# A change to a kernel

A Trainium2 kernel in raw Bass. Each change is traced through the code before it is run; then its result is given, and at the end why.

## The inputs

From the reference program:

~~~python
D_MODEL = 1024
BATCH = 1
SEQ = 512
DEPTH = 1
MEM_LEN = 256
RET_HEADS = 4
RET_HEAD_DIM = 128
RET_WIDTH = RET_HEADS * RET_HEAD_DIM
DIFF_HEADS = 4
DIFF_HALF_DIM = 64
DIFF_V_DIM = 2 * DIFF_HALF_DIM
DIFF_WIDTH = DIFF_HEADS * DIFF_V_DIM
MIX_WIDTH = RET_WIDTH + DIFF_WIDTH
IN_COLS = 4 * RET_WIDTH + 3 * DIFF_WIDTH
MEM_HEADS = 4
MEM_HEAD_DIM = D_MODEL // MEM_HEADS
D_FF = 2816
CHUNK = 128
Q_BLOCK = 128
EPS = 1e-6
NEG_BIG = -1e30
NEG_INF = -1e30
BIG = 1e30
NSA_HEADS = 16
NSA_GROUPS = 4
NSA_HPG = NSA_HEADS // NSA_GROUPS
NSA_DH = 64
NSA_SCALE = NSA_DH ** -0.5
CMP_BLOCK = 32
CMP_STRIDE = 16
CMP_HIDDEN = 128
SEL_BLOCK = 64
SEL_TOPK = 16
N_LOCAL_FORCED = 2
WINDOW = 512
SEL_QBLOCK = 32
WIN_QBLOCK = 128
ML_HEADS = 4
ML_DH = 128
ML_CHUNK = 64
CONV_WIDTH = 4
MEM_DH = 128
MEM_SCALE = MEM_DH ** -0.5
D_FF_2 = -(-8 * D_MODEL // (3 * 256)) * 256
N_BRANCH = 3
NSA_Q = NSA_HEADS * NSA_DH
NSA_KV = NSA_GROUPS * NSA_DH
ML_W = ML_HEADS * ML_DH
def setup_inputs(seed=0):
    out = dict(first_inputs(seed))
    for name, value in second_inputs(seed + 1).items():
        if name != "x":
            out[name + "_2"] = value
    return out
def setup_inputs(seed=0):
    import zlib
    import numpy as np
    out = dict(_drawn_inputs(seed))
    spreads = {}
    factors = {'norm_ffn1': 3.304,
     'ret_norm': 5.545,
     'diff_q_norm': 4.184,
     'diff_k_norm': 4.155,
     'diff_norm': 3.497,
     'norm_mem_q': 8.0,
     'norm_mem_kv': 8.0,
     'mem_q_norm': 8.0,
     'mem_k_norm': 8.0,
     'norm_ffn2': 6.054,
     'cmp_pe_k_2': 64.0,
     'ml_conv_b_2': 28.545,
     'g_mem_2': 5.377,
     'cmp_w1_k_2': 5.018,
     'cmp_w2_k_2': 5.064,
     'cmp_pe_v_2': 8.0,
     'ml_head_g_2': 8.0}
    for name, (base, spread) in spreads.items():
        noise = np.random.default_rng([zlib.crc32(name.encode()), seed]).standard_normal(out[name].shape)
        drawn = base * np.exp(spread * noise) if base else spread * noise
        out[name] = __import__('jax').numpy.asarray(drawn.astype(out[name].dtype))
    for name, factor in factors.items():
        out[name] = (out[name] * factor).astype(out[name].dtype)
    return out
~~~

## The kernel

This version passes the check below. Parts that the changes do not touch are left out, as marked.

~~~python
from contextlib import ExitStack, contextmanager
import numpy as np
import concourse.bass as bass
from concourse import mybir
F32 = mybir.dt.float32
F32R = mybir.dt.float32r
ACT = mybir.ActivationFunctionType
ALU = mybir.AluOpType
AX = mybir.AxisListType
P = 128
D = 1024
T = 512
M = 256
KD = D // P
TT = T // P
MT = M // P
FF = 2816
KF = FF // P
EPS = 1e-6
NEG = -1e30
HEADS = 4
CMP_L, CMP_S, CMP_N = 32, 16, 31
# ... lines 23 to 26 left out
RING = 4
# ... lines 28 to 31 left out
C_MQ, C_MK = 92, 94
# ... lines 33 to 37 left out
NPAR = C_PE + CMP_L
K_ID, K_ONE, K_BLK = 0, 128, 256
# ... lines 40 to 43 left out
K_CADD = 1536
# ... lines 45 to 59 left out
MIX = dict(products=36, splits=36, highs=36, free0=8, free1=8, free2=7, free3=2, free4=25, free5=25, free6=17, free7=9,
           strips=4, decays=4, scores=48, stats=17, spreads=16, sqs=16, rcp=16, rinv=16, normed=16, negmax=16, exps=32,
           dve=71, probs=16, turned=16, outs=8, gated=3, cats=4, hhis=KD, hlos=KD, plows=3, xs=8, squares=8, sums=8,
# ... lines 63 to 65 left out
KV1 = dict(products=16, pieces=2, free0=2, free1=2, free2=2, free3=2, free4=1, free5=1, free6=1, free7=1, sqs=1, rcp=1, rinv=1,
           turned=1, dve=2)
MEMA = dict(products=16, splits=16, highs=16, free0=4, free1=4, free2=4, free4=4, free5=4, free6=8, free7=4, stats=4,
            spreads=4, sqs=4, rcp=4, rinv=4, normed=4, scores=8, negmax=8, dve=20, probs=8, turned=8, outs=8, hhis=KD,
            hlos=KD, plows=3, xs=8, squares=8, sums=8, cleared=1)
NJ = 32
CMP = dict(products=4, splits=4, highs=4, free0=2, free1=2, dve=2, acts=2, stats=2, free3=2, turned=2, free6=2)
NP = NJ // 2
NSA = dict(products=4, splits=4, highs=4, free0=1, free1=1, free2=1, free3=1 + NP, heads=1, twins=1,
           scores=8 + NJ, free4=4 + NP, free5=4 + NP, cmps=4, exps=4 + NJ,
           dve=20 + NJ, probs=4 + NJ, turned=4 + NJ, free6=4 + NP, outs=2, free7=2)
GATES = dict(outs=1, free7=1, gates=1, acts=5, free2=1, dve=4, stats=2, free3=2, turned=1, free6=1)
SPREAD = dict(scores=8, free4=4, free5=4)
ML = dict(products=4, splits=4, highs=4, free0=2, free1=1, free2=1, heads=1, dve=15, convs=2, exps=4, scores=4, free4=2,
          free5=2, outs=1, turned=1, free6=1, free7=1, sqs=1, stats=1, free3=1, rcp=1, rinv=1, cats=1)
MEM2 = dict(products=3, splits=1, highs=1, free0=1, free1=1, free2=1, scores=4, free4=2, free5=2, negmax=4, exps=4,
            dve=4, probs=4, turned=4, free6=4, outs=1, free7=1)
# ... lines 83 to 89 stand in the diff
    (KF // 2, FFN_UP, [8] * 4), (1, FFN_DOWN, [k for k in CHUNKS for _ in range(KD)]),
]
def slots_used(panels):
    return panels if panels <= SLOTS else RING
def slot_loads(events):
# ... lines 95 to 97 left out
class Counts:
    def __init__(self):
        self.base = {**{f"free{b}": 1 for b in range(8)}, "cats": 1, "xs": 1}
        self.turn, self.events = None, {}
    def at(self, name, more=0):
        value = self.base.get(name, 0) + more
        if self.turn is not None and self.events.get(name, 0):
            value = self.turn * self.events[name] + value
        return value
    def past(self, events, turns=1):
        for name, k in events.items():
            self.base[name] = self.base.get(name, 0) + k * turns
        for slot, k in slot_loads(events):
            self.base[f"loads{slot}"] = self.base.get(f"loads{slot}", 0) + k * turns
# ... lines 112 to 119 left out
def build(nc, xT, memT, mem2T, par, con, tab, headtab, w8, w7, w4, gatew, cmpw1, cmpw2, outT):
    with ExitStack() as ctx:
# ... lines 122 to 127 left out
        bank = [ctx.enter_context(nc.psum_tensor(f"bank{b}", [P, 512], F32)) for b in range(8)]
        x = sb("x", KD, T)
        hhi, hlo = sbr("hhi", KD, T), sbr("hlo", KD, T)
        hid = sb("hid", KF, T)
# ... lines 132 to 138 left out
        params = sb("params", NPAR)
# ... lines 140 to 145 left out
        rinv = sb("rinv", T)
# ... lines 147 to 186 left out
        km = big8[:, 4:8, :]
        vm = memh[:, :, :].rearrange("p k m -> p (k m)").rearrange("p (t c) -> p t c", t=MT)
        gqk = lanes[:, 48:50]
# ... lines 190 to 193 left out
        ident, ones, blocks64 = consts[:, K_ID:K_ID + P], consts[:, K_ONE:K_ONE + P], consts[:, K_BLK:K_BLK + P]
        negmax, esum = lanes[:, 0:2], lanes[:, 4:8]
        negmax4, maxs4, vsum = lanes[:, 0:4], lanes[:, 20:24], lanes[:, 24:40]
        ms, root_ms = hp[:, 0:8], hp[:, 8:16]
# ... lines 198 to 217 left out
        products = sem("panel_products")
        stats = sem("sums_over_partitions")
        scores = sem("scores_made")
        turned = sem("probs_turned")
        outs = sem("attention_out")
        gates_made = sem("gates_made")
        rcp = sem("reciprocal_mean_square")
# ... lines 225 to 230 left out
        xs = sem("x_tiles")
# ... lines 232 to 237 left out
        dves = sem("vector_steps")
        rinvs = sem("inverse_rms")
        squares = sem("squares")
        sqs = sem("head_squares")
# ... lines 242 to 253 left out
        def _(sp):
            n = Counts()
            panel = {8: 0, 7: 0, 4: 0}
            source = {8: w8, 7: w7, 4: w4}
            before = RING
            for phase, (turns, events, ktiles) in enumerate(STREAM):
                c = slots_used(len(ktiles))
                per = {k: ktiles.count(k) for k in set(ktiles)}
                first = 0
# ... lines 263 to 269 stand in the diff
                            part = src[6 * h + w:6 * h + w + 2].rearrange("b p k c -> p b (k c)")
                            dst = slot[p % RING][:, 4 * h:4 * h + 4, :].rearrange("p (b k) c -> p b (k c)", b=2)
                            sp.dma_start(dst, part).then_inc(loaded[p % RING], 16)
                    before = RING
                    n.past(events)
                    continue
                if events is MEMA:
                    for p in range(16):
                        sp.wait_ge(products, n.at("products", p + 1 - RING))
                        src = w8[panel[8] + (6 * (p // 2) + 2 + p % 2 if p < 8 else 16 + p)]
                        sp.dma_start(slot[p % RING][:, :, :], src).then_inc(loaded[p % RING], 16)
                    panel[8] += 32
                    before = RING
                    n.past(events)
                    continue
                if events is MIX:
                    at = panel[8]
                    for p in range(36):
                        sp.wait_ge(products, n.at("products", p + 1 - RING))
                        dst, i, d = slot[p % RING][:, :, :], (p - 8) // 5, (p - 8) % 5
# ... lines 290 to 299 left out
                        sp.dma_start(dst, src).then_inc(loaded[p % RING], 16)
# ... lines 301 to 322 left out
            for k in range(KD):
                sp.wait_ge(xs, done + k + 1)
# ... lines 325 to 327 left out
        def _(pool):
# ... lines 329 to 335 left out
            def add_square(k, parity, width=T):
                pool.wait_ge(squares, n.at("squares", k + 1))
                pool.wait_ge(sums, n.at("sums", k))
                pool.tensor_tensor(ssum[:, 0:width], ssum[:, 0:width], sq[:, parity, 0:width],
                                   ALU.add).then_inc(sums, 1)
# ... lines 341 to 345 left out
            def split(nth, j, product=None, kt=KD, load=1):
                if product != "act":
                    pool.wait_ge(loaded[j], 16 * n.at(f"loads{j}", load))
                    pool.wait_ge(products, n.at("products", product))
                w, (high, low) = slot[j][:, 0:kt, :], (parts[nth % 2][:, c, 0:kt, :] for c in range(2))
                if product != "act":
                    pool.tensor_tensor(high, w, nought.unsqueeze(2).to_broadcast([P, KD, P]), ALU.add).then_inc(highs, 1)
                pool.wait_ge(highs, n.at("highs", nth + 1))
                pool.tensor_tensor(low, w, high.bitcast(F32), ALU.subtract).then_inc(splits, 1)
# ... lines 355 to 364 left out
            def ffn(memory=False):
# ... lines 366 to 375 left out
                for q in range(DOWN):
                    if q == 2:
                        cleared_before_turns()
                    split(q, q % RING, "act", CHUNKS[q // KD])
# ... lines 380 to 384 left out
            def out_product(events):
                cleared_before_turns()
                for q in range(KD):
                    split(q, q % RING, "act")
                    if q >= 2:
                        add_square(q - 2, q % 2)
                for k in range(KD - 2, KD):
                    add_square(k, k % 2)
                n.past(events)
            sum_tiles(0)
            n.past(SQUARES)
# ... lines 396 to 404 stand in the diff
            clear_sum(0)
            pool.wait_ge(cleared, n.at("cleared", 1))
            for p in range(30, 36):
                split(p, p % RING, "act")
                add_square(p - 30, p % 2)
            for k in range(KD - 2, KD):
# ... lines 411 to 418 stand in the diff
                                   ALU.subtract).then_inc(plows, 1)
            clear_sum(0)
            pool.wait_ge(cleared, n.at("cleared", 1))
            for p in range(10, 16):
                split(p, p % RING, "act")
# ... lines 424 to 426 left out
            n.past(MEMA)
# ... lines 428 to 433 left out
            for j in range(4):
                split(j, j, j - 1 if j >= 2 else 0)
# ... lines 436 to 458 left out
        def _(pe):
            n = Counts()
            def panel(j, out, moving, stationary_tokens=False, k0=0, ks_=KD, start=True, stop=True, load=1):
                pe.wait_ge(loaded[j], 16 * n.at(f"loads{j}", load))
# ... lines 463 to 499 left out
            def emptied(b, more=0):
                pe.wait_ge(free[b], n.at(f"free{b}", more))
# ... lines 502 to 531 left out
            def out_product(events):
                for m in range(KD):
                    if "xs" in events and m >= 2:
                        pe.wait_ge(xs, n.at("xs", m - 1))
# ... lines 536 to 547 left out
            def turn_probs(k, tile, source, p):
                pe.wait_ge(probs, n.at("probs", p))
                emptied(6, k)
                for b in range(tile):
                    mm = pe.transpose(bank[6][:, b * P:(b + 1) * P], source[:, b * P:(b + 1) * P], ident)
                mm.then_inc(turned, 1)
# ... lines 554 to 566 left out
            norm()
            n.past(NORM)
            ffn(True)
            def memory_pass(p):
                q, at = p % 4, 2 * (p // 4)
# ... lines 572 to 577 stand in the diff
                    out = bank[at + t][:, :].rearrange("p (a c) -> p a c", a=4)
                    for j in range(2):
                        k = 2 * q + j
# ... lines 581 to 603 stand in the diff
                pe.wait_ge(splits, n.at("splits", p + 1))
                for t in range(TT):
                    tokens = slice(t * P, (t + 1) * P)
                    out = bank[banks[t]][:, :].rearrange("p (h c) -> p h c", h=HEADS)
                    if q == 0:
# ... lines 609 to 624 left out
            def dense(p, a, b):
                out, (high, low) = bank[(p - 8) % 3][:, :], (parts[p % 2][:, c, :, :] for c in range(2))
                if a == 0:
                    pe.wait_ge(splits, n.at("splits", p + 1))
                    if p >= 31:
                        pe.wait_ge(xs, n.at("xs", p - 30))
# ... lines 631 to 638 left out
            def column_sums(v, matrix=ones[:, 0:1]):
                w = matrix.shape[1]
                pe.wait_ge(sqs, n.at("sqs", v + 1))
# ... lines 642 to 647 left out
            def spread(v, w=1):
                pe.wait_ge(rinvs, n.at("rinv", v + 1))
# ... lines 650 to 677 left out
            def turn_row(i, row):
# ... lines 679 to 682 left out
                mm.then_inc(turned, 1)
# ... lines 684 to 805 left out
            last_tile(28, 7, 1)
            late(29, 0, 6, True)
            last_tile(29, 7, 1)
            last_tile(28, 3, 2).then_inc(products, 1)
            last_tile(29, 3, 2).then_inc(products, 1)
# ... lines 811 to 818 stand in the diff
                if a == 0:
                    pe.wait_ge(splits, n.at("splits", p + 1))
                    if p >= 10:
                        pe.wait_ge(xs, n.at("xs", p - 9))
                    else:
# ... lines 824 to 834 left out
            def query_sums(h):
                pe.wait_ge(sqs, n.at("sqs", h + 1))
# ... lines 837 to 851 left out
            def turn_pair(h, pair):
# ... lines 853 to 858 left out
                mm.then_inc(turned, 1)
# ... lines 860 to 976 left out
            mm.then_inc(turned, 1)
# ... lines 978 to 1003 left out
            mm.then_inc(turned, 1)
# ... lines 1005 to 1081 left out
            def normed_sum():
                pe.wait_ge(sqs, n.at("sqs"))
                stat(-1, ones, sqh[:, 0, :])
            def mlstm_turn(tails):
# ... lines 1086 to 1109 left out
                mm.then_inc(turned, 1)
# ... lines 1111 to 1151 left out
        def _(act):
            n = Counts()
            act.dma_start(params[:, :], par).then_inc(params_loaded, 16)
# ... lines 1155 to 1160 left out
            def square(k, parity, source, first=False):
                if not (first and k < 2):
                    act.wait_ge(sums, n.at("sums", k - 1))
                act.activation(sq[:, parity, 0:source.shape[1]], source, ACT.Square).then_inc(squares, 1)
            def root(k):
                act.wait_ge(rcp, n.at("rcp", k + 1))
                act.activation(rinv[:, :], var[:, :], ACT.Sqrt).then_inc(rinvs, 1)
            def head_square(k, half, source, read):
                act.wait_ge(stats, n.at("stats", read))
                act.activation(sqh[:, half, 0:source.shape[1]], source, ACT.Square).then_inc(sqs, 1)
            def copy(out, source, b, scale=1.0):
                act.activation(out, source, ACT.Copy, scale=scale).then_inc(free[b], 1)
            def high_part(nth, j, product, load=1, kt=KD):
                act.wait_ge(loaded[j], 16 * n.at(f"loads{j}", load))
                if product is not None:
                    act.wait_ge(products, n.at("products", product))
                act.activation(parts[nth % 2][:, 0, 0:kt, :], slot[j][:, 0:kt, :], ACT.Copy).then_inc(highs, 1)
            def out_product(source, written, count, events, square_of):
# ... lines 1179 to 1181 left out
                for k in range(KD):
                    act.activation(hhi[:, k, :], source[:, k, :], ACT.Copy).then_inc(hhis, 1)
# ... lines 1184 to 1189 left out
            def x_square(k):
                act.wait_ge(xs, n.at("xs", k + 1))
# ... lines 1192 to 1196 left out
            def norm(ffn=False):
# ... lines 1198 to 1201 left out
                for k in range(KD):
                    act.wait_ge(h32s, n.at("h32s", k + 1))
                    act.activation(hhi[:, k, :], h32[:, k, :], ACT.Copy).then_inc(hhis, 1)
                n.past(NORM)
            def ffn_up():
                for part in EARLY:
# ... lines 1208 to 1222 left out
                    for k in part[1]:
                        act.activation(stores[0][0][:, k, :], hid[:, k, :], ACT.Copy).then_inc(hhis, 1)
# ... lines 1225 to 1231 left out
            def ffn_down(square_of, memory=False):
                def hidden_highs(c, since=0, until=None):
                    k0 = sum(CHUNKS[:c])
                    for k in range(since, until or CHUNKS[c]):
                        act.activation(stores[c % 2][0][:, k, :], hid[:, k0 + k, :], ACT.Copy).then_inc(hhis, 1)
# ... lines 1237 to 1265 left out
            def exponential(k, width):
                act.wait_ge(negmaxs, n.at("negmax", k + 1))
                act.activation(ex[:, k % 3, 0:width], sc[:, k % 2, 0:width], ACT.Exp, bias=negmax[:, k % 2:k % 2 + 1],
                               accum_out=esum[:, k % 3:k % 3 + 1]).then_inc(exps, 1)
            def place_turned(k, i, blocks):
                act.wait_ge(turned, n.at("turned", k + 1))
                copy(PT[:, 0:blocks, i * P:(i + 1) * P],
                     bank[6][:, 0:blocks * P].rearrange("p (a b) -> p a b", a=blocks), 6)
            act.wait_ge(x_loaded, 16)
            for k in range(KD):
                square(k, k % 2, x[:, k, :], first=True)
            n.past(SQUARES)
# ... lines 1278 to 1307 stand in the diff
                act.activation(sqh[:, v % 2, :], bank[b][:, :], ACT.Square).then_inc(sqs, 1)
                copy(out, bank[b][:, :], b, gain)
            def head_root(v, w=1):
                act.wait_ge(rcp, n.at("rcp", v + 1))
                if w == 2:
                    act.activation(rinv[:, :].rearrange("p (a b) -> p a b", b=64),
                                   ms[:, 0:8].unsqueeze(2).to_broadcast([P, 8, 64]), ACT.Sqrt).then_inc(rinvs, 1)
                else:
                    act.activation(root_ms[:, 0:4], ms[:, 0:4], ACT.Sqrt).then_inc(rinvs, 1)
            def row_exponentials(i, row):
                act.wait_ge(negmaxs, n.at("negmax", 4 * i + row + 1))
                for m in range(2):
                    a, width = 2 * (row % 2) + m, (row + 1) * P
                    act.activation(exm[a][:, 0:width], scm[a][:, 0:width], ACT.Exp, bias=negmax4[:, a:a + 1],
                                   accum_out=esum[:, a:a + 1]).then_inc(exps, 1)
# ... lines 1323 to 1326 left out
            def high_tile(k):
                act.activation(hhi[:, k, :], hid[:, k, :], ACT.Copy).then_inc(hhis, 1)
# ... lines 1329 to 1396 left out
            head_squares(NORM_R[i], 7, hid[:, i, :], params[:, C_RET:C_RET + 1])
# ... lines 1398 to 1401 left out
            high_tile(3)
            for p in range(30, 36):
                high_part(p, p % RING, p - 1, load=1 + p // RING)
                x_square(p - 30)
            for k in range(KD - 2, KD):
# ... lines 1407 to 1412 stand in the diff
                    act.wait_ge(products, n.at("products", p + 1))
                    if c == 0 and h >= 1:
                        act.wait_ge(stats, n.at("stats", h))
                    made = act.activation(sqh[:, c, :], bank[c][:, :], ACT.Square)
                    if c == 1:
                        made.then_inc(sqs, 1)
                    copy((qs, ks)[h % 2][:, c, :], bank[c][:, :], c, gqk[:, c:c + 1])
                    dense_high(p + 2, 2)
                head_root(h)
            def memory_exponentials(h, pair):
                act.wait_ge(negmaxs, n.at("negmax", 2 * h + pair + 1))
                for s in range(2):
                    a = 2 * pair + s
                    made = act.activation(exm[a][:, 0:M], bank[4 + pair][:, s * M:(s + 1) * M], ACT.Exp,
                                          bias=negmax4[:, a:a + 1], accum_out=esum[:, a:a + 1])
                made.then_inc(free[4 + pair], 1)
            def place_pair(h, pair):
                act.wait_ge(turned, n.at("turned", 2 * h + pair + 1))
                copy(PT[:, 2 * (h % 2):2 * (h % 2) + 2, pair * M:(pair + 1) * M],
                     bank[6][:, :].rearrange("p (j n) -> p j n", j=MT), 6)
# ... lines 1433 to 1450 left out
            for c in range(2):
                act.wait_ge(outs, n.at("outs", 7 + c))
                act.activation(hhi[:, 6 + c, :], bank[(7, 2)[c]][:, :], ACT.Copy).then_inc(hhis, 1)
# ... lines 1454 to 1465 left out
            for k in range(KD):
                act.wait_ge(xs, n.at("xs", k + 1))
# ... lines 1468 to 1478 left out
            act.activation(lf[:, 3, :, :], lf[:, 3, :, :], ACT.Exp, scale=-1.0).then_inc(acts, 1)
# ... lines 1480 to 1487 left out
            act.activation(rows[0:4, 3, :], rows[0:4, 2, :], ACT.Exp, scale=-1.0).then_inc(acts, 1)
# ... lines 1489 to 1493 left out
            act.activation(pebias[:, 0:1], bank[3][:, bias_at:bias_at + 1], ACT.Copy).then_inc(acts, 1)
            act.wait_ge(acts, n.at("acts", 1))
            act.activation(hidk, bank[3][:, 0:all_n], ACT.Silu, bias=pebias[:, 0:1]).then_inc(free[3], 1)
            act.wait_ge(turned, n.at("turned", 1))
            act.activation(pebias[:, 1:2], bank[6][:, bias_at:bias_at + 1], ACT.Copy).then_inc(acts, 1)
# ... lines 1499 to 1508 left out
            with n.turns(act, GROUPS, NSA) as i:
# ... lines 1510 to 1518 left out
                def place_compressed(s):
                    act.wait_ge(turned, n.at("turned", s + 1))
# ... lines 1521 to 1533 left out
                for p in range(NP + 2):
                    if p >= 2:
                        for odd in range(2):
                            k, row, b = 2 * (p - 2) + odd, (p - 2) % 4, (6, 3)[odd]
                            act.wait_ge(turned, n.at("turned", 4 + k + 1))
                            copy(PTs[odd][:, 0:row + 1, row * P:(row + 1) * P],
                                 bank[b][:, 0:(row + 1) * P].rearrange("p (a b) -> p a b", a=row + 1), b)
                    if p < NP:
                        for k in (2 * p, 2 * p + 1):
                            b, width = 4 + k % 2, (p % 4 + 1) * P
                            act.wait_ge(free[b], n.at(f"free{b}", 4 + p + 1))
                            act.activation(exs[k % 4][:, 0:width], scs[k % 4][:, 0:width], ACT.Exp,
                                           bias=least[:, k % 4:k % 4 + 1], scale=-1.0,
                                           accum_out=esum[:, k % 4:k % 4 + 1]).then_inc(exps, 1)
# ... lines 1548 to 1560 left out
            with n.turns(act, HEADS, ML):
# ... lines 1562 to 1575 left out
                act.wait_ge(turned, n.at("turned", 1))
# ... lines 1577 to 1609 left out
            for k in range(KD):
                act.wait_ge(xs, n.at("xs", k + 1))
# ... lines 1612 to 1619 left out
        def _(dve):
            n = Counts()
            def reciprocal_mean(k, r, scale, eps, width=T):
                dve.wait_ge(stats, n.at("stats", k + 1))
                dve.tensor_scalar(var[:, 0:width], bank[3][:, 0:width], scale, eps, ALU.mult, ALU.add).then_inc(free[3], 1)
                dve.wait_ge(free[3], n.at("free3", k + 1))
                dve.reciprocal(var[:, 0:width], var[:, 0:width]).then_inc(rcp, 1)
                dve.wait_ge(rinvs, n.at("rinv", r + 1))
            def scaled(out, source, gain, width=T):
                return dve.scalar_tensor_tensor(out, source, gain, rinv[:, 0:width], ALU.mult, ALU.mult)
            def apply_norm(g):
                for k in range(KD + 2):
                    if k < KD:
                        scaled(h32[:, k, :], x[:, k, :], params[:, g + k:g + k + 1]).then_inc(h32s, 1)
# ... lines 1634 to 1649 left out
            def ffn_up():
                done = 0
                for turns, early in EARLY:
                    with n.turns(dve, turns, FFN_UP) as i:
                        for u in range(2):
                            dve.wait_ge(free[0], n.at("free0", u + 1))
                            dve.wait_ge(products, n.at("products", 2 * u + 2))
                            dve.tensor_tensor(tile(hid, i * 2 + (2 * done + u)), silu[:, u, :], bank[1][:, :],
                                              ALU.mult).then_inc(free[1], 1)
# ... lines 1659 to 1667 left out
            def ffn_down(memory_gain=None, into_x=True):
# ... lines 1669 to 1674 left out
                if into_x:
                    for m in range(KD):
                        dve.wait_ge(products, n.at("products", DOWN - KD + m + 1))
                        dve.scalar_tensor_tensor(x[:, m, :], bank[m][:, :], 0.5, x[:, m, :],
                                                 ALU.mult, ALU.add).then_inc(free[m], 1)
# ... lines 1680 to 1685 left out
            def out_x():
                n.past(CLEAR)
                low_parts(hid)
                for k in range(KD):
                    dve.wait_ge(products, n.at("products", k + 1))
                    dve.tensor_tensor(x[:, k, :], bank[k % 2][:, :], x[:, k, :], ALU.add).then_inc(xs, 1)
                n.past(OUT_X)
            def masked_scores(k, width, mask, b_more=0, s_more=0):
# ... lines 1694 to 1696 left out
                dve.tensor_tensor_reduce(sc[:, k % 2, 0:width], bank[b][:, 0:width], mask, 1.0, -3e38,
                                         ALU.add, ALU.max, maxs[:, k % 2:k % 2 + 1]).then_inc(free[b], 1)
                dve.wait_ge(free[b], n.at(f"free{b}", b_more + k // 2 + 1))
                dve.tensor_scalar(negmax[:, k % 2:k % 2 + 1], maxs[:, k % 2:k % 2 + 1], -1.0, None,
                                  ALU.mult).then_inc(negmaxs, 1)
            def normalise(k, width, gate=None, d_more=0, e_more=0, buffers=(ex[:, 0, :], ex[:, 1, :], ex[:, 2, :])):
# ... lines 1703 to 1705 left out
                dve.reciprocal(r, total).then_inc(dves, 1)
                dve.wait_ge(dves, n.at("dve", d_more + k + 1))
                e = buffers[k % len(buffers)][:, 0:width]
                if gate is None:
                    dve.tensor_scalar(e, e, r, None, ALU.mult).then_inc(probs, 1)
                else:
                    dve.tensor_scalar(e, e, r, gate, ALU.mult, ALU.mult).then_inc(probs, 1)
            no_mask = tables[:, K_CAUS:K_CAUS + M]
            for s in (*free, cats, xs):
                dve.sem_inc(s, 1)
            dve.wait_ge(params_loaded, 16)
            dve.wait_ge(tables_loaded, 16)
            dve.tensor_scalar(tables[:, K_CAUS:K_CAUS + T], tables[:, K_CAUS:K_CAUS + T], -1.0, None, ALU.mult)
            n.past(SQUARES)
            norm(G_FFN1)
            n.past(SQUARES)
# ... lines 1722 to 1733 stand in the diff
                done[0] += 1
                return done[0]
            def inverse_mean(v, scale, eps, w=1):
                dve.wait_ge(stats, n.at("stats", 1 + v + 1))
                s = step(dve.tensor_scalar(ms[:, 0:4 * w], bank[3][:, 0:4 * w], scale, eps, ALU.mult, ALU.add))
                dve.wait_ge(dves, n.at("dve", s))
                dve.reciprocal(ms[:, 0:4 * w], ms[:, 0:4 * w]).then_inc(rcp, 1)
            def spread_scaled(v, tile, copied, count):
                dve.wait_ge(copied, count)
                dve.wait_ge(spreads, n.at("spreads", v + 1))
                dve.tensor_tensor(tile, tile, bank[3][:, :], ALU.mult).then_inc(normed, 1)
            def decayed(i, j):
                dve.wait_ge(scores, n.at("scores", 12 * i + 8 + j + 1))
                dve.tensor_tensor(PTr[:, j, j * P:T], bank[4 + j % 2][:, 0:T - j * P], decay[:, 0:T - j * P],
                                  ALU.mult).then_inc(free[4 + j % 2], 1)
            def row_scores(i, row):
                width = (row + 1) * P
                for m in range(2):
                    a = 2 * (row % 2) + m
                    dve.wait_ge(scores, n.at("scores", 12 * i + 2 * row + m + 1))
                    dve.tensor_tensor_reduce(scm[a][:, 0:width], bank[4 + m][:, 0:width], strip[:, T - width:T], 1.0, -3e38,
                                             ALU.add, ALU.max, maxs4[:, a:a + 1]).then_inc(free[4 + m], 1)
# ... lines 1756 to 1758 left out
                dve.tensor_scalar(negmax4[:, at], maxs4[:, at], -1.0, None, ALU.mult).then_inc(negmaxs, 1)
            def row_difference(i, row):
# ... lines 1761 to 1769 left out
                if 4 * i + row >= 2:
                    dve.wait_ge(turned, n.at("turned", 4 * i + row - 1))
                dve.scalar_tensor_tensor(o_sb[:, row % 2, 0:width], e1, r1, e0, ALU.mult, ALU.add).then_inc(probs, 1)
# ... lines 1773 to 1777 left out
            def gate_head(i):
# ... lines 1779 to 1784 left out
                dve.tensor_tensor(hid[:, i, :], hid[:, i, :], silu[:, 0, :], ALU.mult).then_inc(cats, 1)
# ... lines 1786 to 1792 left out
            for t in range(TT):
                dve.wait_ge(dves, n.at("dve", 2 + t + 1))
                dve.scalar_tensor_tensor(vr[:, t, :].rearrange("p (h c) -> p h c", h=HEADS),
                                         vsum[:, 4 * t:4 * t + 4].unsqueeze(2).to_broadcast([P, HEADS, P]), -1.0 / P,
                                         bank[t][:, :].rearrange("p (h c) -> p h c", h=HEADS),
                                         ALU.mult, ALU.add).then_inc(free[t], 1)
# ... lines 1799 to 1830 left out
            inverse_mean(NORM_D[i], 1.0 / P, EPS)
# ... lines 1832 to 1840 left out
            inverse_mean(NORM_R[i], 1.0 / P, EPS)
            retention_head(i)
            gate_head(i)
            low_tile(7, 7)
            low_tile(3, 8, KD - 4)
            for m in range(KD):
                dve.wait_ge(products, n.at("products", 28 + m + 1))
                dve.tensor_tensor(x[:, m, :], bank[(20 + m) % 3][:, :], x[:, m, :], ALU.add).then_inc(xs, 1)
# ... lines 1849 to 1854 stand in the diff
                dve.wait_ge(scores, n.at("scores", 2 * h + pair + 1))
                s = step(dve.tensor_reduce(maxs4[:, at], bank[4 + pair][:, :].rearrange("p (s m) -> p s m", s=2),
                                           AX.X, ALU.max))
                dve.wait_ge(dves, n.at("dve", s))
                dve.tensor_scalar(negmax4[:, at], maxs4[:, at], -1.0, None, ALU.mult).then_inc(negmaxs, 1)
            def memory_probs(h, pair):
                at = slice(2 * pair, 2 * pair + 2)
                dve.wait_ge(free[4 + pair], n.at(f"free{4 + pair}", h + 1))
                s = step(dve.reciprocal(rsm[:, at], esum[:, at]))
                dve.wait_ge(dves, n.at("dve", s))
                for a in (2 * pair, 2 * pair + 1):
                    made = dve.tensor_scalar(exm[a][:, 0:M], exm[a][:, 0:M], rsm[:, a:a + 1], None, ALU.mult)
                made.then_inc(probs, 1)
            for h in range(HEADS):
                dve.wait_ge(stats, n.at("stats", h + 1))
                s = step(dve.tensor_scalar(ms[:, 0:4], bank[3][:, 0:4], 1.0, M * EPS, ALU.mult, ALU.add))
                dve.wait_ge(dves, n.at("dve", s))
                dve.reciprocal(ms[:, 0:4], ms[:, 0:4]).then_inc(rcp, 1)
# ... lines 1873 to 1890 left out
            for m in range(KD):
                dve.wait_ge(products, n.at("products", 8 + m + 1))
                dve.tensor_tensor(x[:, m, :], bank[m % 2][:, :], x[:, m, :], ALU.add).then_inc(xs, 1)
# ... lines 1894 to 1900 left out
            for k in range(KD):
                scaled(x[:, k, :], x[:, k, :], params[:, G_OUT + k:G_OUT + k + 1]).then_inc(xs, 1)
# ... lines 1903 to 1906 left out
            dve.tensor_tensor(ifp[:, :, :], g4[:, :, 48:56],
                              params[:, C_GATEB:C_GATEB + 8].unsqueeze(1).to_broadcast([P, TT, 8]),
                              ALU.add).then_inc(free[2], 1)
# ... lines 1910 to 1915 left out
            dve.wait_ge(turned, n.at("turned", 1))
# ... lines 1917 to 1922 left out
            dve.tensor_tensor(rows[0:4, 2, :], bank[3][0:4, :], rows[0:4, 1, :], ALU.add).then_inc(free[3], 1)
# ... lines 1924 to 1927 left out
            dve.tensor_copy(kvc[:, GROUPS, 0:CMP_L], params[:, C_PE:C_PE + CMP_L]).then_inc(dves, 1)
# ... lines 1929 to 1931 left out
            dve.wait_ge(turned, n.at("turned", 2))
# ... lines 1933 to 1938 left out
            with n.turns(dve, GROUPS, NSA):
# ... lines 1940 to 1944 left out
                def front(s):
                    c4 = sc[:, s % 2, 0:P].rearrange("p (a b) -> p a b", a=4)[:, :, 0:CMP_N]
                    add = tables[:, K_CADD + s * CMP_N:K_CADD + (s + 1) * CMP_N]
                    for odd in range(2):
                        dve.wait_ge(scores, n.at("scores", 2 * s + odd + 1))
                        dve.tensor_tensor(c4[:, odd::2, :],
                                          bank[4 + odd][:, 0:64].rearrange("p (a b) -> p a b", a=2)[:, :, 0:CMP_N],
                                          add.unsqueeze(1).to_broadcast([P, 2, CMP_N]),
                                          ALU.add).then_inc(free[4 + odd], 1)
# ... lines 1954 to 1958 left out
                def back(s):
# ... lines 1960 to 1969 left out
                    if s >= 1:
                        dve.wait_ge(turned, n.at("turned", s))
                    dve.tensor_tensor(pc[:, :, 0:CMP_N], e4, cgate.unsqueeze(2).to_broadcast([P, 4, CMP_N]),
                                      ALU.mult).then_inc(probs, 1)
# ... lines 1974 to 1979 left out
                for p in range(NP + 1):
                    if p < NP:
                        width = (p % 4 + 1) * P
                        for k in (2 * p, 2 * p + 1):
# ... lines 1984 to 1986 left out
                            dve.tensor_tensor_reduce(scs[k % 4][:, 0:width], bank[b][:, 0:width],
                                                     tables[:, K_CAUS + T - width:K_CAUS + T], 1.0, 3e38,
                                                     ALU.add, ALU.min, least[:, k % 4:k % 4 + 1]).then_inc(free[b], 1)
# ... lines 1990 to 1995 left out
            dve.wait_ge(turned, n.at("turned"))
            dve.memset(xp[:, :, 0:3], 0.0).then_inc(pads, 1)
            with n.turns(dve, HEADS, ML) as i:
                dve.tensor_scalar(hp[:, 12:16], acol[:, bass.ds(i, 1), :].rearrange("p a t -> p (a t)"), 1.0, None,
                                  ALU.mult)
                dve.tensor_scalar(hp[:, 0:C_HEADN], params[:, bass.ds(C_HEAD + i * C_HEADN, C_HEADN)], 1.0, None,
                                  ALU.mult).then_inc(heads, 1)
                dve.wait_ge(heads, n.at("heads", 1))
                for c in range(2):
                    dve.wait_ge(free[c], n.at(f"free{c}", 1))
                    y = o_sb[:, c, :]
                    for tap in range(4):
                        w = hp[:, 4 * c + tap:4 * c + tap + 1]
                        if tap == 0:
                            dve.tensor_scalar(y, xp[:, c, 0:T], w, None, ALU.mult).then_inc(dves, 1)
                        else:
                            dve.wait_ge(dves, n.at("dve", 4 * c + tap))
                            dve.scalar_tensor_tensor(y, xp[:, c, tap:tap + T], w, y, ALU.mult, ALU.add).then_inc(dves, 1)
                for j in range(TT):
                    w = T - j * P
                    dve.scalar_tensor_tensor(hid[:, 18 + j, 0:w], negM[:, bass.ds(i, 1), j * P:T].rearrange("p a t -> p (a t)"),
                                             hp[:, 12 + j:13 + j], tables[:, K_CAUST:K_CAUST + w],
                                             ALU.add, ALU.add).then_inc(dves, 1)
                for j in range(TT):
# ... lines 2020 to 2022 left out
                    dve.scalar_tensor_tensor(PT[:, j, j * P:T], bank[b][:, 0:w], P ** -0.5, hid[:, 18 + j, 0:w],
                                             ALU.mult, ALU.mult).then_inc(free[b], 1)
# ... lines 2025 to 2027 left out
                dve.reciprocal(var[:, :], var[:, :]).then_inc(dves, 1)
                dve.wait_ge(dves, n.at("dve", 14))
                dve.wait_ge(outs, n.at("outs", 1))
                dve.tensor_tensor(o_sb[:, 0, :], bank[7][:, :], var[:, :], ALU.mult).then_inc(free[7], 1)
# ... lines 2032 to 2035 left out
                dve.tensor_tensor(tile(hid, i + 8), o_sb[:, 1, :], silu[:, 0, :], ALU.mult).then_inc(cats, 1)
# ... lines 2037 to 2042 left out
            with n.turns(dve, KD, MERGE) as i:
                for j in range(3):
                    dve.wait_ge(free[0], n.at("free0", j + 1))
                    dve.wait_ge(products, n.at("products", 2 * j + 2))
                    dve.tensor_tensor(ex[:, j, :], silu[:, j, :], bank[1][:, :], ALU.mult).then_inc(free[1], 1)
# ... lines 2048 to 2104 left out
    I = {k: _np.asarray(v) for k, v in inputs.items()}
# ... lines 2106 to 2195 left out
~~~

## The check

Each version is built for the chip and then run in the instruction-level simulator with its race detector on. The run must end, and the outputs must be finite and agree with the reference within bounds. A version can fail by a data race, a semaphore race, a deadlock, NaN or inf, wrong values, a read of memory that it has not written, or a refusal by the build. The simulator fills memory that was never written with NaN and refuses most reads of bytes that still belong to an earlier tile.

## Change 1, to the kernel above

~~~diff
--- before.py
+++ after.py
@@ -83,7 +83,7 @@
 MERGE = dict(products=6, splits=3, highs=3, free0=3, free1=3, dve=2)
 STREAM = [
     (KF // 2, FFN_UP, [8] * 4), (1, FFN_DOWN, [k for k in CHUNKS for _ in range(KD)]),
-    (1, KV1, [8] * 16), (1, MIX, [8] * 36), (1, MEMA, [8] * 16),
+    (1, MIX, [8] * 36), (1, KV1, [8] * 16), (1, MEMA, [8] * 16),
     (KF // 2, FFN_UP, [8] * 4), (1, FFN_DOWN, [k for k in CHUNKS for _ in range(KD)]),
     (1, CMP, [8] * 4), (GROUPS, NSA, [8] * 4), (HEADS, ML, [8] * 4), (HEADS, MEM2, [8] * 3),
     (KD, MERGE, [8, 8, 8, 4, 8, 4]), (1, OUT_Z, [8] * 8),
@@ -263,7 +263,7 @@
                 if events is KV1:
                     for p in range(16):
                         sp.wait_ge(products, n.at("products", p + 1 - RING))
-                        first_k = panel[8] + 36 + 12 * (p // 4 % 2)
+                        first_k = panel[8] + 12 * (p // 4 % 2)
                         w = 4 * (p // 8)
                         src = w8[first_k:first_k + 12, :, 2 * (p % 4):2 * (p % 4) + 2, :]
                         for h in range(2):
@@ -396,9 +396,8 @@
             n.past(NORM)
             ffn(True)
             n.past(NORM)
-            n.past(KV1)
             for p in range(30):
-                split(p, p % RING, "act" if 10 <= p < 28 else -KV1["products"] if p < 2 else p - 1, load=1 + p // RING)
+                split(p, p % RING, "act" if 10 <= p < 28 else p - 1, load=1 + p // RING)
             for a, k in enumerate(LATE[3:]):
                 pool.wait_ge(hhis, n.at("hhis", LATE.index(k) + 1))
                 pool.tensor_tensor(hlo[:, k, :], hid[:, k, :], hhi[:, k, :].bitcast(F32), ALU.subtract).then_inc(plows, 1)
@@ -411,8 +410,9 @@
                 add_square(k, k % 2)
             n.past(MIX)
             n.past(NORM)
+            n.past(KV1)
             for p in range(10):
-                split(p, p % RING, "act" if p >= 2 else p - 1, load=1 + p // RING)
+                split(p, p % RING, "act" if p >= 2 else -KV1["products"], load=1 + p // RING)
             for a in range(3):
                 pool.wait_ge(hhis, n.at("hhis", a + 4))
                 pool.tensor_tensor(hlo[:, a + 3, :], hid[:, a + 3, :], hhi[:, a + 3, :].bitcast(F32),
@@ -572,6 +572,7 @@
                 pe.wait_ge(loaded[p % RING], 16 * n.at(f"loads{p % RING}", 2 + p // RING * 2))
                 if p == 0:
                     pe.wait_ge(mems, n.at("mems"))
+                    pe.wait_ge(xs, n.at("xs"))
                 for t in range(MT):
                     if q == 0:
                         emptied(at + t)
@@ -581,23 +582,8 @@
                         mm = pe.matmul(out, memh[:, k, t * P:(t + 1) * P], slot[p % RING][:, j::2, :],
                                        start=(q == 0 and j == 0), stop=(q == 3 and j == 1))
                 mm.then_inc(products, 1)
-            memory_pass(0)
-            memory_pass(1)
             norm()
             n.past(NORM)
-            for p in range(2, 12):
-                memory_pass(p)
-            for b in range(4):
-                emptied(b, 1)
-            for h in range(HEADS):
-                for c in range(2):
-                    for t in range(MT):
-                        mm = pe.transpose(bank[h][:, c * M + t * P:c * M + (t + 1) * P],
-                                          km[:, 2 * (h // 2) + t, (2 * (h % 2) + c) * P:(2 * (h % 2) + c + 1) * P], ident)
-            mm.then_inc(turned, 1)
-            for p in range(12, 16):
-                memory_pass(p)
-            n.past(KV1)
             h_done = n.at("hlos")
             def values(p, banks, ready=None):
                 q, (high, low) = p % 4, (parts[p % 2][:, c, :, :] for c in range(2))
@@ -811,8 +797,23 @@
             for p in range(30, 36):
                 dense(p, 0, 24)
             n.past(MIX)
+            memory_pass(0)
+            memory_pass(1)
             norm()
             n.past(NORM)
+            for p in range(2, 12):
+                memory_pass(p)
+            for b in range(4):
+                emptied(b, 1)
+            for h in range(HEADS):
+                for c in range(2):
+                    for t in range(MT):
+                        mm = pe.transpose(bank[h][:, c * M + t * P:c * M + (t + 1) * P],
+                                          km[:, 2 * (h // 2) + t, (2 * (h % 2) + c) * P:(2 * (h % 2) + c + 1) * P], ident)
+            mm.then_inc(turned, 1)
+            for p in range(12, 16):
+                memory_pass(p)
+            n.past(KV1)
             h_done = n.at("hlos")
             def query(p, a, b):
                 out, (high, low) = bank[p % 2][:, :], (parts[p % 2][:, c, :, :] for c in range(2))
@@ -1278,30 +1279,6 @@
             norm(ffn=True)
             ffn_of_memory(1)
             norm()
-            for f in range(2):
-                act.wait_ge(products, n.at("products", 4 * (f + 1)))
-                for t in range(MT):
-                    for a in range(2):
-                        at = 4 * f + 2 * t + a
-                        sq_of = act.activation(hid[:, at // 2, (at % 2) * M:(at % 2 + 1) * M], bank[2 * f + t][:, a * M:(a + 1) * M], ACT.Square,
-                                               accum_out=ms[:, at:at + 1])
-            sq_of.then_inc(sqs, 1)
-            act.wait_ge(rcp, n.at("rcp", 1))
-            act.activation(root_ms, ms, ACT.Sqrt).then_inc(rinvs, 1)
-            act.wait_ge(rinvs, n.at("rinv", 1))
-            for f in range(2):
-                for t in range(MT):
-                    b, at = 2 * f + t, 4 * f + 2 * t
-                    act.activation(km[:, b, 0:M], bank[b][:, 0:M], ACT.Copy, scale=root_ms[:, at:at + 1])
-                    copy(km[:, b, M:2 * M], bank[b][:, M:2 * M], b, root_ms[:, at + 1:at + 2])
-            act.wait_ge(turned, n.at("turned", 1))
-            for h in range(HEADS):
-                copy(km[:, h, :], bank[h][:, :], h)
-            act.wait_ge(products, n.at("products", 16))
-            for f in range(2):
-                for t in range(MT):
-                    copy(vm[:, t, f * 512:(f + 1) * 512], bank[4 + 2 * f + t][:, :], 4 + 2 * f + t)
-            n.past(KV1)
             def head_squares(v, b, out, gain):
                 if v >= 2:
                     act.wait_ge(stats, n.at("stats", v))
@@ -1407,6 +1384,30 @@
                 x_square(k)
             n.past(MIX)
             norm()
+            for f in range(2):
+                act.wait_ge(products, n.at("products", 4 * (f + 1)))
+                for t in range(MT):
+                    for a in range(2):
+                        at = 4 * f + 2 * t + a
+                        sq_of = act.activation(hid[:, at // 2, (at % 2) * M:(at % 2 + 1) * M], bank[2 * f + t][:, a * M:(a + 1) * M], ACT.Square,
+                                               accum_out=ms[:, at:at + 1])
+            sq_of.then_inc(sqs, 1)
+            act.wait_ge(rcp, n.at("rcp", 1))
+            act.activation(root_ms, ms, ACT.Sqrt).then_inc(rinvs, 1)
+            act.wait_ge(rinvs, n.at("rinv", 1))
+            for f in range(2):
+                for t in range(MT):
+                    b, at = 2 * f + t, 4 * f + 2 * t
+                    act.activation(km[:, b, 0:M], bank[b][:, 0:M], ACT.Copy, scale=root_ms[:, at:at + 1])
+                    copy(km[:, b, M:2 * M], bank[b][:, M:2 * M], b, root_ms[:, at + 1:at + 2])
+            act.wait_ge(turned, n.at("turned", 1))
+            for h in range(HEADS):
+                copy(km[:, h, :], bank[h][:, :], h)
+            act.wait_ge(products, n.at("products", 16))
+            for f in range(2):
+                for t in range(MT):
+                    copy(vm[:, t, f * 512:(f + 1) * 512], bank[4 + 2 * f + t][:, :], 4 + 2 * f + t)
+            n.past(KV1)
             def query_tiles(h):
                 for c in range(2):
                     p = 2 * h + c
@@ -1722,12 +1723,6 @@
             ffn_up()
             ffn_down(G_MEMKV)
             norm(G_MIX)
-            dve.tensor_tensor(gqk, params[:, C_MQ:C_MQ + 2], params[:, C_MK:C_MK + 2], ALU.mult).then_inc(dves, 1)
-            dve.wait_ge(sqs, n.at("sqs", 1))
-            dve.tensor_scalar(ms, ms, 1.0 / M, EPS, ALU.mult, ALU.add).then_inc(dves, 1)
-            dve.wait_ge(dves, n.at("dve", 2))
-            dve.reciprocal(ms, ms).then_inc(rcp, 1)
-            n.past(KV1)
             done = [0]
             def step(instruction):
                 instruction.then_inc(dves, 1)
@@ -1849,6 +1844,12 @@
             assert done[0] == MIX["dve"], done
             n.past(MIX)
             norm(G_MEMQ)
+            dve.tensor_tensor(gqk, params[:, C_MQ:C_MQ + 2], params[:, C_MK:C_MK + 2], ALU.mult).then_inc(dves, 1)
+            dve.wait_ge(sqs, n.at("sqs", 1))
+            dve.tensor_scalar(ms, ms, 1.0 / M, EPS, ALU.mult, ALU.add).then_inc(dves, 1)
+            dve.wait_ge(dves, n.at("dve", 2))
+            dve.reciprocal(ms, ms).then_inc(rcp, 1)
+            n.past(KV1)
             done[0] = 0
             def memory_maxima(h, pair):
                 at = slice(2 * pair, 2 * pair + 2)
~~~

### Trace

1. Inventory, in diff order.
- STREAM: KV1 moves behind MIX.
- SP: the KV1 source base drops its 36.
- Pool: `n.past(KV1)` moves behind MIX and its NORM. The `-KV1["products"]` argument moves from MIX panels 0, 1 to MEMA panels 0, 1.
- PE: memory passes and km transposes move behind MIX, with a new `xs` wait at p=0. Banks 0 to 7, memh, km and slots are touched.
- Act: squares into hid 0..3, sums into ms, root_ms, and the km and vm copies move behind the MEMQ norm.
- DVE: gqk and the ms reciprocal move behind `norm(G_MEMQ)`.

2. Does SP read the right weights? Old KV1 used `panel[8] + 36` and did not advance `panel[8]`. MEMA addresses from `panel[8]` without 36, so the passing code must advance by 36 in MIX. KV1 p=0 now takes offsets 0,1 and 6,7. Panel p=4 adds 12, and p=15 has w=4 and offsets 16,17 and 22,23. MEMA queries take 2,3,8,9,14,15,20,21. These fit one 24-panel layout, so the base is right.

3. Ring reuse: KV1 p=0 waits for MIX products 33, so panel 32 has left slot 0. MEMA p=0 waits for KV1 product 13, so panel 12 has left slot 0. Each KV1 slot load is two DMAs. `2 + p // RING * 2` asks for 2 at p=0 and 8 at p=15, both full totals. The next DMA on that semaphore follows the product, so no partial sum passes the wait.

4. Are split buffers free? MIX p=0 waits base-1. FFN_DOWN makes a multiple of KD products, an even count, so its last panel used parts[1] and the one before used parts[0]; p=1 waits for all. MEMA p=0 and 1 wait base-16, which is the end of MIX. KV1 never touches parts. Both are closed by `split`'s products wait.

5. Can memory_pass(0) write bank 0 while DVE still adds it into x? MIX dense outputs rotate over banks 0, 1, 2, and their last reads increment `xs`, not free. The added `pe.wait_ge(xs, n.at("xs"))` waits for all eight, so every such read has ended. It also covers bank 2 at p=4. Bank 3 at p=4 comes after `n.past(NORM)` and `emptied(3)`, which cover the statistics reads. Banks 4 to 7 are first used at p=8 and p=12 under `emptied`.

6. Do memh and km survive MIX? vm views all of memh (KD*M = 2048 = MT*1024), and earlier vm and km were written before MIX and read in MEMA. MIX and the MEMQ norm therefore already had to preserve both ranges. The count `mems` is unchanged.

7. Scratch: act writes hid 0..3 and ms after four KV1 products. PE began those after all MIX `xs`, hence after the out-product consumed the high and low parts of hid. Earlier ms and root_ms readers feed the heads in that product. The h32 relation is the same one the G_MIX norm had: act's squares follow its norm in both versions.

8. Is gqk ready for `query_tiles`? DVE increments dves on gqk, then on the scaled ms, waits for 2, and increments rcp by the reciprocal. Act waits rcp 1 in KV1 before any query copy. That closes gqk. `done[0] = 0` follows `n.past(KV1)`, so MEMA steps count from the right base.

9. Cycle check: PE pass 0 needs DVE's MIX adds, which need product 36. Passes 0 and 1 do not hold bank 3, so norm statistics proceed, then DVE and act finish norm. PE reaches product 8, act squares, DVE makes rcp, act frees banks 0..3, and PE passes `emptied(b, 1)` and transposes. Act waits turned 1, then products 16. No wait points backwards.

10. MEMA after KV1: bank 3 has no MEMA free count. `query_sums(0)` waits sqs, incremented by act after its km copy from bank 3; the Trainium skill's TensorE page calls the ScalarE queue strict FIFO. km and vm copies also precede act's query copies. vm overwrites memh only after `products` 16. The guard before query writes bank 0 is left out, as are the first bank guards in MIX; those lines cannot be judged.

11. Low halves: Pool's MEMA split(0) waits for the slot's post-KV1 load total. Its highs increments start after it saw MIX's 36th high. The hand-over to act at p=2 keeps its former form.

12. Weighing: no printed fault appears. The riskiest new access is pass 0 writing banks 0 and 1 after the MIX output product, closed by the new `xs` wait. The remaining risk is in the unseen first guards of MIX and MEMA. The forecast is a pass.

Verdict before the run: it passes the check (chance of passing: 85 in 100).

### Result

The version passed the check. It also gave the right result on a Trainium2 chip.

## Why change 1 passed

A near version failed with a data race:

~~~text
PsumBankConflict: PSUM bank conflict (core 0): PE WRITE(bank1) and the earlier DVE READ(bank1) both use PSUM bank 1, partitions 0-31, and nothing orders them: the earlier instruction is DVE instruction #333 and engine PE is only synchronized with DVE instructions through #332.
Prior Instruction I-11013 : DVE TensorTensor wait:S[panel_products]>=110 out=[dt.float32@x_set+2560:[[4096, 128], [1, 512]]] in=[dt.float32@bank1_set:[[512, 128], [1, 512]], dt.float32@x_set+2560:[[4096, 128], [1, 512]]] op=AluOpType.add  update:S[x_tiles]++1
[cut]
~~~

From that version to this one:

~~~diff
--- before.py
+++ after.py
@@ -573,4 +573,5 @@
                 if p == 0:
                     pe.wait_ge(mems, n.at("mems"))
+                    pe.wait_ge(xs, n.at("xs"))
                 for t in range(MT):
                     if q == 0:
~~~

The easiest place to break was the first write of `memory_pass(0)` to banks 0 and 1, now issued straight after MIX's `dense(p, 0, 24)`. DVE's residual adds read `bank[(20 + m) % 3]` and increment only `xs`, never `free`, so `emptied(at + t)` cannot cover them. Inside `dense`, PE waits `n.at("xs", p - 30)`. Its last call, p=35, waits for five adds, m=0 to 4. The adds m=5, 6 and 7, on banks 1, 2 and 0, remain open.

The near version's message names this pair. The add at `x_set+2560` is tile 5 (2560 / 512), reading bank 1, and PE "is only synchronized with DVE instructions through #332", one short of #333. The message does not print the PE instruction; it is likely pass 0 with t=1.

The added `pe.wait_ge(xs, n.at("xs"))` stands after `n.past(MIX)`, so it waits for all eight adds before the first KV1 matmul. It covers bank 2 at p=4 too. In the kernel before the change, the passes ran ahead of MIX, so these adds were not their predecessors.

The deciding rule, from the PSUM page, is that two engines must not touch one bank and quadrant at once. The message enforces it as an ordering rule.

The trace in hindsight. The forecast was right. Step 5 decided it: MIX's last bank reads increment `xs` rather than free, and the new wait takes all eight. It did not count what already protected PE, which was five adds through p=35. Step 7 closed the h32 relation by likeness to the G_MIX norm, without quoting the allocation. Steps 10 and 12 left the first bank guards of MIX and MEMA open because those lines are left out. The simulator pass shows no conflict found there, and the chip run gave the right result, which does not by itself prove the order.

To carry over. When a PE phase is moved behind another, find which semaphore the last readers of its first PSUM banks increment, and count how far PE has already waited on it; a wait on the bank's free count misses reads that increment something else and that no counted free increment covers.
